# Early activation-table loads on the scalar engine, and a reordered, batched expert-routing block on the vector engine

A Trainium2 kernel in raw Bass, reviewed for correctness before it was run.

## The reference

~~~python
import math
import jax
import jax.numpy as jnp
from jax import lax
import numpy as np
D_MODEL = 1024
BATCH = 1
SEQ = 256
DEPTH = 2
PLE_DIM = 256
EPS = 1e-6
N_ATTN_HEADS = 8
N_BUCKETS = 32
MAX_DISTANCE = 128
SC_WIDTH = D_MODEL // 2
CONV_WIDTH = 3
SWA_HEADS = N_ATTN_HEADS
SWA_KV_HEADS = 2
SWA_HEAD_DIM = (D_MODEL // 2) // SWA_HEADS
SWA_WINDOW = 128
SWA_BLOCK = 128
SWA_Q_WIDTH = SWA_HEADS * SWA_HEAD_DIM
SWA_KV_WIDTH = SWA_KV_HEADS * SWA_HEAD_DIM
D_IN_EVEN = 3 * SC_WIDTH + SWA_Q_WIDTH + 2 * SWA_KV_WIDTH
MOBA_HEADS = N_ATTN_HEADS
MOBA_HEAD_DIM = D_MODEL // MOBA_HEADS
MOBA_BLOCK = 256
MOBA_TOPK = 3
MOBA_Q_CHUNK = 32
D_FF = ((8 * D_MODEL // 3 + 127) // 128) * 128
N_EXPERTS = 8
TOP_K = 2
D_FF_EXPERT = 7 * D_MODEL // 2
N_EVEN = (DEPTH + 1) // 2
N_ODD = DEPTH // 2
kernel_name = "hybrid_conv_swa_moba_moe_trunk"
def rms_norm(x, g):
    xf = x.astype(jnp.float32)
    y = xf * lax.rsqrt(jnp.mean(xf * xf, axis=-1, keepdims=True) + EPS)
    return (y * g.astype(jnp.float32)).astype(x.dtype)
def t5_bucket(dist):
    d = jnp.maximum(dist, 0).astype(jnp.int32)
    max_exact = N_BUCKETS // 2
    scaled = jnp.log(jnp.maximum(d, max_exact).astype(jnp.float32) / max_exact) / math.log(MAX_DISTANCE / max_exact)
    large = jnp.minimum(max_exact + (scaled * (N_BUCKETS - max_exact)).astype(jnp.int32), N_BUCKETS - 1)
    return jnp.where(d < max_exact, d, large)
def short_conv_mixer(b_gate, c_gate, u, conv_w):
    cu = c_gate * u
    y = lax.conv_general_dilated(
        cu, conv_w[:, None, :].astype(cu.dtype), window_strides=(1,),
        padding=[(CONV_WIDTH - 1, 0)], dimension_numbers=("NWC", "WIO", "NWC"),
        feature_group_count=cu.shape[-1])
    return b_gate * y
def sliding_window_attention(q, k, v, sinks, rel_bias):
    bsz, seq, n_h, hd = q.shape
    n_kv = k.shape[2]
    grp = n_h // n_kv
    nb = seq // SWA_BLOCK
    blk = SWA_BLOCK
    qb = q.reshape(bsz, nb, blk, n_kv, grp, hd)
    def band(t):
        tb = t.reshape(bsz, nb, blk, n_kv, hd)
        prev = jnp.concatenate([jnp.zeros_like(tb[:, :1]), tb[:, :-1]], axis=1)
        return jnp.concatenate([prev, tb], axis=2)
    kw, vw = band(k), band(v)
    logits = jnp.einsum("bnqkgd,bnjkd->bnkgqj", qb, kw,
                        preferred_element_type=jnp.float32) * (hd ** -0.5)
    qi = jnp.arange(blk)[:, None]
    kj = jnp.arange(2 * blk)[None, :]
    diff = qi - kj + blk
    kpos = jnp.arange(nb)[:, None, None] * blk - blk + kj[None]
    valid = (diff >= 0)[None] & (diff < SWA_WINDOW)[None] & (kpos >= 0)
    bias = rel_bias[t5_bucket(diff)].astype(jnp.float32)
    bias = bias.transpose(2, 0, 1).reshape(n_kv, grp, blk, 2 * blk)
    logits = jnp.where(valid[None, :, None, None], logits + bias, -jnp.inf)
    sink = jnp.broadcast_to(sinks.astype(jnp.float32).reshape(1, 1, n_kv, grp, 1, 1),
                            logits.shape[:-1] + (1,))
    probs = jax.nn.softmax(jnp.concatenate([logits, sink], axis=-1), axis=-1)[..., :-1]
    out = jnp.einsum("bnkgqj,bnjkd->bnqkgd", probs.astype(v.dtype), vw)
    return out.reshape(bsz, seq, n_h * hd)
def moba_attention(q, k, v, rel_bias):
    bsz, seq, n_h, hd = q.shape
    bs = MOBA_BLOCK
    s_pad = ((seq + bs - 1) // bs) * bs
    pad = [(0, 0), (0, s_pad - seq), (0, 0), (0, 0)]
    q, k, v = jnp.pad(q, pad), jnp.pad(k, pad), jnp.pad(v, pad)
    nblk = s_pad // bs
    topk = min(MOBA_TOPK, nblk)
    scale = hd ** -0.5
    kb = k.reshape(bsz, nblk, bs, n_h, hd)
    kmean = jnp.mean(kb.astype(jnp.float32), axis=2)
    gate = jnp.einsum("bshd,bnhd->bhsn", q.astype(jnp.float32), kmean)
    qblk = jnp.arange(s_pad) // bs
    past = jnp.arange(nblk)[None, :] < qblk[:, None]
    gate = jnp.where(past[None, None], gate, -jnp.inf)
    _, sel = lax.top_k(gate, topk)
    sel_valid = sel < qblk[None, None, :, None]
    kbh = kb.transpose(0, 3, 1, 2, 4)
    vbh = v.reshape(bsz, nblk, bs, n_h, hd).transpose(0, 3, 1, 2, 4)
    bi = jnp.arange(bsz)[:, None, None, None]
    hi = jnp.arange(n_h)[None, :, None, None]
    hi5 = jnp.arange(n_h)[None, :, None, None, None]
    qc_len = MOBA_Q_CHUNK
    n_chunks = s_pad // qc_len
    def chunk(c):
        start = c * qc_len
        qc = lax.dynamic_slice_in_dim(q, start, qc_len, axis=1)
        selc = lax.dynamic_slice_in_dim(sel, start, qc_len, axis=2)
        validc = lax.dynamic_slice_in_dim(sel_valid, start, qc_len, axis=2)
        kg = kbh[bi, hi, selc]
        vg = vbh[bi, hi, selc]
        qpos = start + jnp.arange(qc_len)
        kpos_sel = selc[..., None] * bs + jnp.arange(bs)
        d_sel = qpos[None, None, :, None, None] - kpos_sel
        l_sel = jnp.einsum("bqhd,bhqtjd->bhqtj", qc, kg,
                           preferred_element_type=jnp.float32) * scale
        l_sel = l_sel + rel_bias[t5_bucket(d_sel), hi5].astype(jnp.float32)
        l_sel = jnp.where(validc[..., None], l_sel, -jnp.inf)
        l_sel = l_sel.reshape(bsz, n_h, qc_len, topk * bs)
        own = start // bs
        ko = lax.dynamic_slice_in_dim(k, own * bs, bs, axis=1)
        vo = lax.dynamic_slice_in_dim(v, own * bs, bs, axis=1)
        d_own = qpos[:, None] - (own * bs + jnp.arange(bs))[None, :]
        l_own = jnp.einsum("bqhd,bjhd->bhqj", qc, ko,
                           preferred_element_type=jnp.float32) * scale
        l_own = l_own + rel_bias[t5_bucket(d_own)].astype(jnp.float32).transpose(2, 0, 1)[None]
        l_own = jnp.where((d_own >= 0)[None, None], l_own, -jnp.inf)
        probs = jax.nn.softmax(jnp.concatenate([l_sel, l_own], axis=-1), axis=-1).astype(v.dtype)
        p_sel, p_own = probs[..., : topk * bs], probs[..., topk * bs:]
        out = jnp.einsum("bhqj,bhqjd->bqhd", p_sel, vg.reshape(bsz, n_h, qc_len, topk * bs, hd))
        return out + jnp.einsum("bhqj,bjhd->bqhd", p_own, vo)
    outs = lax.map(chunk, jnp.arange(n_chunks))
    out = outs.transpose(1, 0, 2, 3, 4).reshape(bsz, s_pad, n_h * hd)
    return out[:, :seq]
def swiglu(x, w_gate, w_up, w_down):
    return (jax.nn.silu(x @ w_gate) * (x @ w_up)) @ w_down
def moe_swiglu(x, w_router, w_gate, w_up, w_down):
    logits = (x @ w_router).astype(jnp.float32)
    top_vals, top_idx = lax.top_k(logits, TOP_K)
    top_w = jax.nn.softmax(top_vals, axis=-1)
    gates = jnp.sum(jax.nn.one_hot(top_idx, N_EXPERTS, dtype=jnp.float32) * top_w[..., None], axis=-2)
    out = jnp.zeros_like(x)
    for e in range(N_EXPERTS):
        out = out + gates[..., e:e + 1].astype(x.dtype) * swiglu(x, w_gate[e], w_up[e], w_down[e])
    return out
def per_layer_embedding(h, p_i, g, w_gate, w_proj):
    return h + jax.nn.sigmoid(rms_norm(h, g) @ w_gate) * (p_i @ w_proj)
def setup_inputs(seed: int = 0) -> dict:
    key = jax.random.key(seed)
    ks = iter(jax.random.split(key, 40))
    f32 = jnp.float32
    def dense(shape, fan_in):
        return jax.random.normal(next(ks), shape, f32) * (fan_in ** -0.5)
    def gain(shape):
        return 1.0 + 0.05 * jax.random.normal(next(ks), shape, f32)
    return {
        "x": jax.random.normal(next(ks), (BATCH, SEQ, D_MODEL), f32),
        "p": jax.random.normal(next(ks), (DEPTH, BATCH, SEQ, PLE_DIM), f32),
        "rel_bias": 0.5 * jax.random.normal(next(ks), (N_BUCKETS, N_ATTN_HEADS), f32),
        "final_norm": gain((D_MODEL,)),
        "e_norm_mix": gain((N_EVEN, D_MODEL)),
        "e_w_in": dense((N_EVEN, D_MODEL, D_IN_EVEN), D_MODEL),
        "e_conv_w": dense((N_EVEN, CONV_WIDTH, SC_WIDTH), CONV_WIDTH),
        "e_sinks": 0.5 * jax.random.normal(next(ks), (N_EVEN, SWA_HEADS), f32),
        "e_w_out": dense((N_EVEN, SC_WIDTH + SWA_Q_WIDTH, D_MODEL), SC_WIDTH + SWA_Q_WIDTH),
        "e_norm_ffn": gain((N_EVEN, D_MODEL)),
        "e_ffn_gate": dense((N_EVEN, D_MODEL, D_FF), D_MODEL),
        "e_ffn_up": dense((N_EVEN, D_MODEL, D_FF), D_MODEL),
        "e_ffn_down": dense((N_EVEN, D_FF, D_MODEL), D_FF),
        "e_norm_ple": gain((N_EVEN, D_MODEL)),
        "e_ple_gate": dense((N_EVEN, D_MODEL, D_MODEL), D_MODEL),
        "e_ple_proj": dense((N_EVEN, PLE_DIM, D_MODEL), PLE_DIM),
        "o_norm_mix": gain((N_ODD, D_MODEL)),
        "o_w_qkv": dense((N_ODD, D_MODEL, 3 * D_MODEL), D_MODEL),
        "o_w_o": dense((N_ODD, D_MODEL, D_MODEL), D_MODEL),
        "o_norm_ffn": gain((N_ODD, D_MODEL)),
        "o_router": dense((N_ODD, D_MODEL, N_EXPERTS), D_MODEL),
        "o_exp_gate": dense((N_ODD, N_EXPERTS, D_MODEL, D_FF_EXPERT), D_MODEL),
        "o_exp_up": dense((N_ODD, N_EXPERTS, D_MODEL, D_FF_EXPERT), D_MODEL),
        "o_exp_down": dense((N_ODD, N_EXPERTS, D_FF_EXPERT, D_MODEL), D_FF_EXPERT),
        "o_norm_ple": gain((N_ODD, D_MODEL)),
        "o_ple_gate": dense((N_ODD, D_MODEL, D_MODEL), D_MODEL),
        "o_ple_proj": dense((N_ODD, PLE_DIM, D_MODEL), PLE_DIM),
    }
def reference(x, p, rel_bias, final_norm,
              e_norm_mix, e_w_in, e_conv_w, e_sinks, e_w_out,
              e_norm_ffn, e_ffn_gate, e_ffn_up, e_ffn_down,
              e_norm_ple, e_ple_gate, e_ple_proj,
              o_norm_mix, o_w_qkv, o_w_o, o_norm_ffn, o_router,
              o_exp_gate, o_exp_up, o_exp_down,
              o_norm_ple, o_ple_gate, o_ple_proj):
    bsz, seq, _ = x.shape
    splits_even = [SC_WIDTH, 2 * SC_WIDTH, 3 * SC_WIDTH, 3 * SC_WIDTH + SWA_Q_WIDTH,
                   3 * SC_WIDTH + SWA_Q_WIDTH + SWA_KV_WIDTH]
    h = x
    for i in range(DEPTH):
        j = i // 2
        if i % 2 == 0:
            z = rms_norm(h, e_norm_mix[j]) @ e_w_in[j]
            b_gate, c_gate, u, q, k, v = jnp.split(z, splits_even, axis=-1)
            a_out = short_conv_mixer(b_gate, c_gate, u, e_conv_w[j])
            b_out = sliding_window_attention(
                q.reshape(bsz, seq, SWA_HEADS, SWA_HEAD_DIM),
                k.reshape(bsz, seq, SWA_KV_HEADS, SWA_HEAD_DIM),
                v.reshape(bsz, seq, SWA_KV_HEADS, SWA_HEAD_DIM),
                e_sinks[j], rel_bias)
            h = h + jnp.concatenate([a_out, b_out], axis=-1) @ e_w_out[j]
            h = h + swiglu(rms_norm(h, e_norm_ffn[j]), e_ffn_gate[j], e_ffn_up[j], e_ffn_down[j])
            h = per_layer_embedding(h, p[i], e_norm_ple[j], e_ple_gate[j], e_ple_proj[j])
        else:
            qkv = rms_norm(h, o_norm_mix[j]) @ o_w_qkv[j]
            q, k, v = jnp.split(qkv, 3, axis=-1)
            shp = (bsz, seq, MOBA_HEADS, MOBA_HEAD_DIM)
            c_out = moba_attention(q.reshape(shp), k.reshape(shp), v.reshape(shp), rel_bias)
            h = h + c_out @ o_w_o[j]
            h = h + moe_swiglu(rms_norm(h, o_norm_ffn[j]), o_router[j],
                               o_exp_gate[j], o_exp_up[j], o_exp_down[j])
            h = per_layer_embedding(h, p[i], o_norm_ple[j], o_ple_gate[j], o_ple_proj[j])
    return rms_norm(h, final_norm)
_drawn_inputs = setup_inputs
def setup_inputs(seed=0):
    import zlib
    import numpy as np
    out = dict(_drawn_inputs(seed))
    spreads = {}
    factors = {'e_sinks': 4.742, 'o_norm_ple': 66.872, 'e_norm_ple': 3.262, 'o_norm_mix': 2.96}
    for name, (base, spread) in spreads.items():
        noise = np.random.default_rng([zlib.crc32(name.encode()), seed]).standard_normal(out[name].shape)
        drawn = base * np.exp(spread * noise) if base else spread * noise
        out[name] = jnp.asarray(drawn.astype(out[name].dtype))
    for name, factor in factors.items():
        out[name] = (out[name] * factor).astype(out[name].dtype)
    return out
~~~

## The kernel before

This version passed the check below.

Parts that the change does not touch are left out, as marked.

~~~python
from contextlib import ExitStack
import numpy as np
import concourse.bass as bass
from concourse import mybir
F32 = mybir.dt.float32
F32R = mybir.dt.float32r
I32 = mybir.dt.int32
ALU = mybir.AluOpType
ACT = mybir.ActivationFunctionType
AX = mybir.AxisListType.X
P = 128
SEQ, D, HEADS, BUCKETS, PLE = 256, 1024, 8, 32, 256
TT = SEQ // P
KC = D // P
EPS = 1e-6
HALF = 512
MASKED = -1e30
DIAGS = 3 * P
SC = D // 2
SWA_D, SWA_KV, SWA_WINDOW = 64, 2, 128
MOBA_D = D // HEADS
D_FF = 2816
PAIRS = D_FF // (2 * P)
EXPERTS, TOP_K, D_FFE = 8, 2, 3584
BLOCKS = D_FFE // HALF
EXTRA = 3
JOBS = EXPERTS + EXTRA
TILE = 2048
RAW, SPLIT = 6, 3
Q0_T, KV_T, CONV_T = 0, 2, 3
OUT0_T = 9
FFN_T = 13
PLE0_T = FFN_T + 3 * PAIRS
QK_T = PLE0_T + 5
V_T = QK_T + 8
OUT1_T = V_T + 4
PROJ1_T = OUT1_T + 4
MOE_T = PROJ1_T + 1
JOB_TILES = 6 * BLOCKS
GATE1_T = MOE_T
assert JOB_TILES % RAW == 0 and RAW % SPLIT == 0
C_IDENT, C_TRI, C_IOTA, C_ONES = 0, P, 2 * P, 3 * P
C_BEFORE = 4 * P
C_EIDX = C_BEFORE + EXPERTS * EXPERTS
C_END = C_EIDX + EXPERTS
def shape_constants():
# ... lines 47 to 50 left out
    c[:, C_ONES:C_ONES + P] = 1.0
    e = np.arange(EXPERTS)
    c[:, C_BEFORE:C_EIDX] = (e[None] < e[:, None]).reshape(-1)
    c[:, C_EIDX:C_END] = e
# ... lines 55 to 65 left out
def trunk(nc, x, p, rel_bias, final_norm, e_norm_mix, e_w_in, e_conv_w, e_sinks, e_w_out,
# ... lines 67 to 71 left out
    diag_dram = nc.dram_tensor("diag_scratch", (2, HEADS, P, DIAGS), F32, kind="Internal").ap()
    with ExitStack() as ctx:
        def sb(name, shape, dt=F32):
            return ctx.enter_context(nc.sbuf_tensor(name, shape, dt))
        def sem(name):
            return ctx.enter_context(nc.semaphore(name))
# ... lines 78 to 87 left out
        p_lo = sb("p_lo", [P, 2, 2, SEQ], F32R)
        r_raw = sb("r_raw", [P, KC, EXPERTS])
        r_hi = sb("r_hi", [P, KC, EXPERTS], F32R)
        r_lo = sb("r_lo", [P, KC, EXPERTS], F32R)
        zeros_r = sb("zeros_r", [P, P], F32R)
        gain = sb("gain", [P, 2, D])
        cst = sb("cst", [P, C_END])
        rel = sb("rel", [BUCKETS + 1, HEADS])
        bias = sb("bias", [P, HEADS, DIAGS])
# ... lines 97 to 118 left out
        v1 = work[:, 4 * D:6 * D].rearrange("p (t n) -> p t n", t=TT)
        silu = work[:, 0:HALF]
        hid = work[:, HALF:2 * HALF]
        sig = work[:, 2 * D:4 * D].rearrange("p (b n) -> p b n", b=4)
        y_sb = work[:, 2 * D:3 * D]
        pick = work[:, 3 * D:3 * D + 2 * P].rearrange("p (t s) -> p t s", t=TT)
        pick_g = work[:, 3 * D + 2 * P:3 * D + 4 * P].rearrange("p (t s) -> p t s", t=TT)
        place = work[:, 3 * D + 4 * P:3 * D + 6 * P]
        route = work[:, 4 * D:5 * D]
        hid_hi, hid_lo = m_hi[:, 0:2], m_lo[:, 0:2]
        hidT_hi = m_hi[:, 0:2].rearrange("p a (b s) -> p (a b) s", b=2)
        hidT_lo = m_lo[:, 0:2].rearrange("p a (b s) -> p (a b) s", b=2)
        jobs = sb("jobs", [P, JOBS + 1, 2, TT])
        job = sb("job", [P, 1, 2, TT])
        job_int = sb("job_int", [1, 4], I32)
        ident = cst[:, C_IDENT:C_IDENT + P]
        iota = cst[:, C_IOTA:C_IOTA + P]
        bank = [ctx.enter_context(nc.psum_tensor(f"bank{i}", [P, HALF], F32)) for i in range(8)]
        tile_loaded = [sem(f"tile_loaded{i}") for i in range(RAW)]
        hi_made, lo_made, tile_used = sem("hi_made"), sem("lo_made"), sem("tile_used")
        x_loaded, cst_loaded = sem("x_loaded"), sem("cst_loaded")
        diag_in_loaded, aux_loaded = sem("diag_in_loaded"), sem("aux_loaded")
        first_gain_loaded = sem("first_gain_loaded")
        gain_loaded = [sem("gain_loaded0"), sem("gain_loaded1")]
        diag_ready, diag_copied = sem("diag_ready"), sem("diag_copied")
        diag_stored = [sem("diag_stored0"), sem("diag_stored1")]
        bias_loaded = [sem("bias_loaded0"), sem("bias_loaded1")]
        taps_ready, taps_made = sem("taps_ready"), sem("taps_made")
        pT_ready, p_hi_made, p_lo_made = sem("pT_ready"), sem("p_hi_made"), sem("p_lo_made")
        r_hi_made, r_lo_made = sem("r_hi_made"), sem("r_lo_made")
        memsets_done = sem("memsets_done")
# ... lines 150 to 162 left out
        logits_ready, route_exp_ready, route_exp_made = sem("logits_ready"), sem("route_exp_ready"), sem("route_exp_made")
        chosen_ready, ranks_ready, jobs_ready = sem("chosen_ready"), sem("ranks_ready"), sem("jobs_ready")
        pick_made, gather_ready, xg_hi_made, xg_lo_made = sem("pick_made"), sem("gather_ready"), sem("xg_hi_made"), sem("xg_lo_made")
        job_read = sem("job_read")
# ... lines 167 to 172 left out
        def job_count(eng):
            eng.wait_ge(jobs_ready, 1)
            return eng.value_load(job_int[0:1, 3:4], min_val=EXPERTS, max_val=JOBS)
        def each_job(eng, body):
            with eng.Fori(0, EXPERTS) as j:
                body(j)
            n = job_count(eng)
            with eng.If(n > EXPERTS):
                with eng.Fori(EXPERTS, n) as j:
                    body(j)
            return n
# ... lines 184 to 198 left out
        def _(sp):
# ... lines 200 to 215 left out
            for i in range(2):
                for part, first in enumerate((SC, 2 * SC, 0)):
                    load(CONV_T + 3 * i + part, cols_of(w_in, first + i * 2 * P, 2 * P))
            for i in range(4):
# ... lines 220 to 225 left out
            with sp.Fori(0, (PAIRS - 1) // 2) as r:
                for u in range(2):
                    i = 1 + u + 2 * r
                    for part, src in enumerate((gate_v[i], up_v[i], down_v[i - 1])):
                        n = FFN_T + 2 + 3 * u + part
                        load(n + 6 * r, src, slot=n % RAW)
# ... lines 232 to 237 left out
            for i in range(4):
                load(OUT1_T + i, rows_of(o_w_o[0], i))
            load(PROJ1_T, rows_of(o_ple_proj[0], 0))
            eg = o_exp_gate[0].rearrange("e (c p) (b n) -> e b p c n", p=P, n=HALF)
            eu = o_exp_up[0].rearrange("e (c p) (b n) -> e b p c n", p=P, n=HALF)
            ed = o_exp_down[0].rearrange("e (i c p) n -> e i p c n", p=P, c=2)
            def expert(j, e):
                base = MOE_T + JOB_TILES * j
                halves = tuple(enumerate(((eg, 0), (eg, 4), (eu, 0), (eu, 4))))
                for i, (w, k) in halves:
                    load(base + i, w[e, 0, :, k:k + 4], slot=(MOE_T + i) % RAW)
# ... lines 249 to 253 left out
                for i in range(2):
                    load(base + (JOB_TILES - 2 + i), ed[e, 2 * BLOCKS - 2 + i], slot=(MOE_T + 4 + i) % RAW)
            with sp.Fori(0, EXPERTS) as j:
                expert(j, j)
            nj = job_count(sp)
            with sp.If(nj > EXPERTS):
                with sp.Fori(EXPERTS, nj) as j:
                    expert(j, sp.value_load(job_int[0:1, bass.ds(j - EXPERTS, 1)], min_val=0, max_val=EXPERTS - 1))
            for i in range(4):
                load(JOB_TILES * nj + (GATE1_T + i), rows_of(o_ple_gate[0], i), slot=(GATE1_T + i) % RAW)
# ... lines 264 to 268 left out
        def _(pool):
# ... lines 270 to 282 left out
            def store_diagonals(layer):
                pool.dma_start(diag_dram[layer], diag[:, layer * DIAGS:(layer + 1) * DIAGS].unsqueeze(1)
                               .broadcast_to((HEADS, P, DIAGS))).then_inc(diag_stored[layer], 16)
            def load_bias(layer):
                pool.wait_ge(diag_stored[layer], 16)
# ... lines 288 to 294 left out
            pool.wait_ge(negmax_ready, HEADS)
            load_bias(1)
            for i in range(2, 7):
                pool.wait_ge(xn_ready, TT * (i - 1))
                load_gain(i)
        @block.scalar
        def _(act):
            act.dma_start(gain[:, 0], bass.AP(tensor=gains[0].tensor, offset=gains[0].offset, ap=[[0, P], [1, D]]))\
               .then_inc(first_gain_loaded, 16)
            act.dma_start(cst[:, :], consts).then_inc(cst_loaded, 16)
            def split(n, slot=None, rounds=None):
                slot = n % RAW if slot is None else slot
                rounds = n // RAW if rounds is None else rounds
                act.wait_ge(tile_loaded[slot], 16 * rounds + 16)
                act.activation(w_hi[:, slot % SPLIT], raw[:, slot], ACT.Copy).then_inc(hi_made, 1)
            def step(n, slot=None, rounds=None):
                act.wait_ge(tile_used, n + 1)
                split(n + SPLIT if slot is None else None, None if slot is None else (slot + SPLIT) % RAW, rounds)
            def norm(i, between):
                for t in range(TT):
                    act.wait_ge(*((h_ready, TT * (i - 1) + t + 1) if i else (x_loaded, 32)))
                    act.activation(xn[:, t], h[:, t], ACT.Square, accum_out=ssq[:, 0, t:t + 1]).then_inc(squares_made, 1)
                if i == 6:
                    return
                between()
                for g, half, t, b in norm_groups(i):
                    act.wait_ge(xT_ready, 4 * i + g + 1)
                    act.activation(x_hi[:, 4 * half:4 * half + 4, t * P:(t + 1) * P],
                                   b[:, :].rearrange("p (c t) -> p c t", c=4), ACT.Copy).then_inc(x_hi_made, 1)
            def attention(layer, extra):
                first = layer * HEADS
                def exponentials(hd):
                    a = first + hd
                    s, st = score[:, a % 2], stat[:, a % 2]
                    act.wait_ge(negmax_ready, a + 1)
                    act.activation(s[:, 0:P], s[:, 0:P], ACT.Exp, bias=st[:, 1, 0:1], accum_out=st[:, 2, 0:1])
                    if layer == 0:
                        act.activation(st[:, 3, :], st[:, 1, :], ACT.Exp, bias=sink[:, hd:hd + 1])
                    act.activation(s[:, P:DIAGS], s[:, P:DIAGS], ACT.Exp, bias=st[:, 1, 1:2],
                                   accum_out=st[:, 2, 1:2]).then_inc(exp_made, 1)
                def output(hd):
# ... lines 336 to 348 left out
            def split_q():
                for n in range(2):
                    act.wait_ge(tile_loaded[n], 16)
                    for dst, src in zip(by_group(w_hi[:, n], True), by_group(raw[:, n], False)):
                        ins = act.activation(dst, src, ACT.Copy)
                    ins.then_inc(hi_made, 1)
            norm(0, split_q)
            split(KV_T)
            for l in range(2):
                act.wait_ge(diag_ready, l + 1)
# ... lines 359 to 376 left out
                    step(OUT0_T + hd // 2 - 2)
            def conv_tile(hd):
                step(CONV_T + hd)
                i, part = hd // 3, hd % 3
                if part == 0:
                    if i:
                        act.wait_ge(conv_made, 1)
                    act.activation(c_sb, bank[(3 * i) % 4][:, :].rearrange("p (j t) -> p j t", j=2), ACT.Copy).then_inc(c_made, 1)
                if part == 2:
                    act.wait_ge(conv_made, i + 1)
                    act.activation(m_hi[:, 2 * i:2 * i + 2], conv_a, ACT.Copy).then_inc(conv_hi_made, 1)
            conv_tile(0)
            conv_tile(1)
            attention(0, beside)
            step(OUT0_T + 2)
            norm(1, lambda: step(OUT0_T + 3))
            def ffn_up(n, i, slot, rounds):
                step(n, slot, rounds[0])
                if not isinstance(i, int):
                    act.wait_ge(hid_made, i)
                act.activation(silu, bank[0][:, :], ACT.Silu).then_inc(silu_made, 1)
                step(n + 1, (slot + 1) % RAW, rounds[1])
            def ffn_hidden(i):
                act.wait_ge(hid_made, i + 1)
                act.activation(hid_hi, hid.rearrange("p (j t) -> p j t", j=2), ACT.Copy).then_inc(hid_hi_made, 1)
            def rounds(n):
                return (n + SPLIT) // RAW
            ffn_up(FFN_T, 0, FFN_T % RAW, (rounds(FFN_T), rounds(FFN_T + 1)))
            ffn_hidden(0)
            with act.Fori(0, (PAIRS - 1) // 2) as r:
                for u in range(2):
                    n = FFN_T + 2 + 3 * u
                    ffn_up(n + 6 * r, 1 + u + 2 * r, n % RAW, (rounds(n) + r, rounds(n + 1) + r))
                    step(n + 2 + 6 * r, (n + 2) % RAW, rounds(n + 2) + r)
                    ffn_hidden(1 + u + 2 * r)
            def sigmoids():
                for b in range(4):
                    act.activation(sig[:, b], bank[4 + b][:, :], ACT.Sigmoid).then_inc(sig_made, 1)
            norm(2, lambda: step(PLE0_T - 1))
            for i in range(4):
                step(PLE0_T + i)
            act.wait_ge(tile_used, PLE0_T + 5)
            sigmoids()
            norm(3, lambda: split(PLE0_T + 4 + SPLIT))
            for i in range(8):
                step(QK_T + i)
                dst = (q1T if i < 4 else k1T)[:, 2 * (i % 4):2 * (i % 4) + 2]
                act.activation(dst, bank[i % 4][:, :].rearrange("p (j t) -> p j t", j=2), ACT.Copy).then_inc(qkv1_made, 1)
            def beside1(hd):
                i = hd
                if hd >= 4:
                    if hd != 6:
                        step(OUT1_T + (0, 1, None, 2)[hd - 4])
                    return
                step(V_T + i)
                act.activation(v1[:, :, i * 2 * P:(i + 1) * 2 * P],
                               bank[i][:, :].rearrange("p (t n) -> p t n", t=TT), ACT.Copy).then_inc(qkv1_made, 1)
            attention(1, beside1)
            norm(4, lambda: step(OUT1_T + 3))
            act.wait_ge(route_exp_ready, 1)
            for t in range(TT):
                act.activation(route[:, 32 + 8 * t:40 + 8 * t], route[:, 8 * t:8 * t + 8], ACT.Exp,
                               bias=route[:, 24 + t:25 + t]).then_inc(route_exp_made, 1)
            step(PROJ1_T)
            for b in range(4):
                act.activation(proj1[:, b], bank[b][:, :], ACT.Copy).then_inc(proj_made, 1)
            def gathered(j):
                act.wait_ge(gather_ready, j + 1)
                for half in range(2):
                    act.activation(x_hi[:, 4 * half:4 * half + 4, 0:P],
                                   bank[4 + half][:, :].rearrange("p (c t) -> p c t", c=4), ACT.Copy).then_inc(xg_hi_made, 1)
            def expert(j):
                done = JOB_TILES * j
                def st(k, b=None):
                    n = MOE_T + k
                    r = (n + SPLIT) // RAW + (JOB_TILES // RAW) * j
                    if b is None:
                        step(n + done, n % RAW, r)
                    else:
                        step(n + done + 6 * b, n % RAW, r + b)
                def silu_of():
                    act.activation(silu, bank[0][:, :], ACT.Silu).then_inc(e_silu_made, 1)
                def hidT_of(b):
                    act.wait_ge(hidT_ready, BLOCKS * j + b + 1)
# ... lines 461 to 468 left out
                act.activation(place, bank[3][:, 0:2 * P], ACT.Copy).then_inc(place_made, 1)
                with act.Fori(1, BLOCKS) as b:
                    st(-2, b)
                    st(-1, b)
                    silu_of()
                    for k in range(4):
                        st(k, b)
                    hidT_of(b)
                gathered(j + 1)
                st(JOB_TILES - 2)
                st(JOB_TILES - 1)
                for half in range(2):
                    act.activation(y_sb[:, half * HALF:(half + 1) * HALF], bank[6 + half][:, :], ACT.Copy).then_inc(y_made, 1)
            gathered(0)
            nj = each_job(act, expert)
            norm(5, lambda: None)
            n = GATE1_T + JOB_TILES * nj
            step(n, GATE1_T % RAW, (GATE1_T + SPLIT) // RAW + (JOB_TILES // RAW) * nj)
            act.wait_ge(tile_used, n + 4)
            sigmoids()
            norm(6, None)
        PASSES = ((0, 1), (1, 0), (0, 0))
        @block.tensor
        def _(pe):
            def three(dst, stat_hl, mov_hl, start, stop, tick=None):
                for i, (a, b) in enumerate(PASSES):
                    mm = pe.matmul(dst, stat_hl[a], mov_hl[b], start=start and i == 0, stop=stop and i == 2)
                if tick is not None:
                    mm.then_inc(tick, 1)
            def w_tile(slot, n):
                return [w[:, slot % SPLIT].rearrange("p (c n) -> p c n", n=n) for w in (w_hi, w_lo)]
            def both(pair, *at):
                return [t[at] for t in pair]
            XHL, MHL = (x_hi, x_lo), (m_hi, m_lo)
            ALL = slice(None)
# ... lines 504 to 585 left out
            pe.wait_ge(aux_loaded, 80)
            pe.transpose(bank[6][:, 0:12], taps, cst[0:12, C_IDENT:C_IDENT + 12]).then_inc(taps_ready, 1)
            pe.wait_ge(taps_made, 1)
            for l in range(2):
# ... lines 590 to 629 left out
            HHL = (hid_hi, hid_lo)
# ... lines 631 to 660 left out
            acc_down(PLE0_T - 1, HHL, PLE0_T - 1, True)
            def gate(i, n, at):
                norm(i)
                pe.wait_ge(x_lo_made, 4 * i + 4)
# ... lines 665 to 771 left out
        def _(ve):
            steps = [0]
            def link(ins):
                ins.then_inc(vec_step, 1)
                steps[0] += 1
                ve.wait_ge(vec_step, steps[0])
            def split(n, slot=None):
                slot = n % RAW if slot is None else slot % RAW
                ve.wait_ge(hi_made, n + 1)
                ve.tensor_tensor(w_lo[:, slot % SPLIT], raw[:, slot], w_hi[:, slot % SPLIT], ALU.subtract).then_inc(lo_made, 1)
            def norm(i, between=None):
# ... lines 783 to 792 left out
                for t in range(TT):
                    ve.scalar_tensor_tensor(out=xn[:, t], in0=h[:, t], scalar=rstd[:, t:t + 1], in1=gain[:, i % 2],
                                            op0=ALU.mult, op1=ALU.mult).then_inc(xn_ready, 1)
                if i == 6:
                    return
# ... lines 798 to 804 left out
            def add_banks(first):
                for t in range(TT):
                    for half in range(2):
                        at = h[:, t, half * HALF:(half + 1) * HALF]
                        ins = ve.tensor_tensor(at, at, bank[first + 2 * t + half][:, :], ALU.add)
                    ins.then_inc(h_ready, 1)
            def attention(layer, scale, extra):
                first = layer * HEADS
                def maxima(hd):
# ... lines 814 to 826 left out
                    else:
                        ve.tensor_scalar(st[:, 1, :], st[:, 0, :], -1.0, None, ALU.mult).then_inc(negmax_ready, 1)
                def output(hd):
                    ve.wait_ge(oT_hi_made, first + hd + 1)
# ... lines 831 to 833 left out
                for hd in range(HEADS):
# ... lines 835 to 842 left out
                    ve.tensor_scalar(s[:, 0:P], s[:, 0:P], st[:, 4, 0:1], None, ALU.mult)
                    ve.tensor_scalar(s[:, P:DIAGS], s[:, P:DIAGS], st[:, 4, 1:2], None, ALU.mult).then_inc(probs_ready, 1)
                    extra(hd)
                    if hd:
# ... lines 847 to 851 left out
            def split_q(n):
                ve.wait_ge(hi_made, n + 1)
                for dst, src, hi in zip(by_group(w_lo[:, n], True), by_group(raw[:, n], False), by_group(w_hi[:, n], True)):
                    ins = ve.tensor_tensor(dst, src, hi, ALU.subtract)
                ins.then_inc(lo_made, 1)
            norm(0, lambda: split_q(0))
            split_q(1)
            split(KV_T)
            for i in range(2):
                split(SPLIT + i)
            for l in range(2):
                ve.wait_ge(p_hi_made, l + 1)
# ... lines 864 to 869 left out
            ve.wait_ge(memsets_done, 2)
            split(SPLIT + 2)
            def beside(hd):
                if hd < 4:
                    conv_tile(hd + 2)
                elif hd % 2:
                    split(OUT0_T + hd // 2 - 2 + SPLIT)
            def conv_tile(hd):
                i, part = hd // 3, hd % 3
                ve.wait_ge(tile_used, CONV_T + hd + 1)
                ps = bank[hd % 4][:, :].rearrange("p (j t) -> p j t", j=2)
                if part == 1:
                    ve.wait_ge(c_made, i + 1)
                    link(ve.tensor_tensor(cu[:, 2 * i:2 * i + 2, 2:SEQ + 2], c_sb, ps, ALU.mult))
                    for tap in range(3):
                        for j in range(2):
                            src, w = cu[:, 2 * i + j, tap:tap + SEQ], conv_w[:, 4 * tap + 2 * i + j:4 * tap + 2 * i + j + 1]
                            if tap == 0:
                                ins = ve.tensor_scalar(conv_y[:, j], src, w, None, ALU.mult)
                            else:
                                ins = ve.scalar_tensor_tensor(out=conv_y[:, j], in0=src, scalar=w, in1=conv_y[:, j],
                                                              op0=ALU.mult, op1=ALU.add)
                        link(ins)
                if part == 2:
                    ve.tensor_tensor(conv_a, conv_y, ps, ALU.mult).then_inc(conv_made, 1)
                    ve.wait_ge(conv_hi_made, i + 1)
                    ve.tensor_tensor(m_lo[:, 2 * i:2 * i + 2], conv_a, m_hi[:, 2 * i:2 * i + 2], ALU.subtract)\
                        .then_inc(conv_lo_made, 1)
                split(CONV_T + hd + SPLIT)
            conv_tile(0)
            conv_tile(1)
            attention(0, SWA_D ** -0.5, beside)
            split(OUT0_T + 2 + SPLIT)
            ve.wait_ge(tile_used, OUT0_T + 4)
            add_banks(0)
            norm(1)
            split(OUT0_T + 3 + SPLIT)
            def hidden(n, i):
                ve.wait_ge(tile_used, n + 1)
                ve.wait_ge(silu_made, i + 1)
                if not isinstance(i, int):
                    ve.wait_ge(hid_lo_made, i)
                ve.tensor_tensor(hid, silu, bank[1][:, :], ALU.mult).then_inc(hid_made, 1)
            def hidden_lo(i):
                ve.wait_ge(hid_hi_made, i + 1)
                ve.tensor_tensor(hid_lo, hid.rearrange("p (j t) -> p j t", j=2), hid_hi, ALU.subtract).then_inc(hid_lo_made, 1)
            split(FFN_T + SPLIT)
            hidden(FFN_T + 1, 0)
            split(FFN_T + 1 + SPLIT)
            hidden_lo(0)
            with ve.Fori(0, (PAIRS - 1) // 2) as r:
                for u in range(2):
                    n = FFN_T + 2 + 3 * u
                    i = 1 + u + 2 * r
                    split(n + SPLIT + 6 * r, n + SPLIT)
                    hidden(n + 1 + 6 * r, i)
                    split(n + 1 + SPLIT + 6 * r, n + 1 + SPLIT)
                    split(n + 2 + SPLIT + 6 * r, n + 2 + SPLIT)
                    hidden_lo(i)
            ve.wait_ge(tile_used, PLE0_T)
            add_banks(4)
            def embed(l, proj):
                for t in range(TT):
                    for half in range(2):
                        b = 2 * t + half
                        ve.wait_ge(sig_made, 4 * l + b + 1)
                        ve.tensor_tensor(sig[:, b], sig[:, b], proj(b), ALU.mult).then_inc(gated_made, 1)
                    for half in range(2):
                        b = 2 * t + half
                        ve.wait_ge(gated_made, 4 * l + b + 1)
                        at = h[:, t, half * HALF:(half + 1) * HALF]
                        ins = ve.tensor_tensor(at, at, sig[:, b], ALU.add)
                    ins.then_inc(h_ready, 1)
            norm(2)
            for i in range(-1, 4):
                split(PLE0_T + i + SPLIT)
            embed(0, lambda b: bank[b][:, :])
            norm(3)
            split(PLE0_T + 4 + SPLIT)
            for i in range(8):
                split(QK_T + i + SPLIT)
            def beside1(hd):
                if hd < 4:
                    split(V_T + hd + SPLIT)
                elif hd != 6:
                    split(OUT1_T + (0, 1, None, 2)[hd - 4] + SPLIT)
            attention(1, MOBA_D ** -0.5, beside1)
            ve.wait_ge(tile_used, OUT1_T + 4)
            add_banks(0)
            norm(4)
            split(OUT1_T + 3 + SPLIT)
            E = EXPERTS
            R = lambda a, n: route[:, a:a + n]
            logit = R(0, 16).rearrange("p (t e) -> p t e", t=TT)
            top, negtop = R(16, 2), R(24, 2)
            ex = R(32, 16).rearrange("p (t e) -> p t e", t=TT)
            rank = R(48, 16).rearrange("p (t e) -> p t e", t=TT)
            chosen = R(64, 16).rearrange("p (t e) -> p t e", t=TT)
            gate = R(80, 16).rearrange("p (t e) -> p t e", t=TT)
            pos1 = R(96, 16).rearrange("p (t e) -> p t e", t=TT)
            den, rden = R(112, 2), R(114, 2)
            over, orank, is_o = R(116, 8), R(124, 8), R(132, 8)
            sums, eid = R(140, 4), R(144, 4)
            tmp = R(160, 64).rearrange("p (e f) -> p e f", e=E)
            tmp2 = R(224, 64).rearrange("p (e f) -> p e f", e=E)
            tmp3 = R(288, 16).rearrange("p (t e) -> p t e", t=TT)
            before = cst[:, C_BEFORE:C_EIDX].rearrange("p (e f) -> p e f", e=E)
            eidx = cst[:, C_EIDX:C_END]
            ve.wait_ge(logits_ready, 1)
            link(ve.tensor_copy(logit, bank[4][:, 0:2 * E].rearrange("p (t e) -> p t e", t=TT)))
            link(ve.tensor_reduce(top, logit, AX, ALU.max))
            ve.tensor_scalar(negtop, top, -1.0, None, ALU.mult).then_inc(route_exp_ready, 1)
            for t in range(TT):
                mine = logit[:, t].unsqueeze(2).broadcast_to((P, E, E))
                other = logit[:, t].unsqueeze(1).broadcast_to((P, E, E))
                ve.tensor_tensor(tmp, other, mine, ALU.is_gt)
                link(ve.tensor_tensor(tmp2, other, mine, ALU.is_equal))
                link(ve.tensor_tensor(tmp2, tmp2, before, ALU.mult))
                link(ve.tensor_tensor(tmp, tmp, tmp2, ALU.add))
                link(ve.tensor_reduce(rank[:, t], tmp, AX, ALU.add))
            ve.tensor_scalar(chosen, rank, TOP_K - 0.5, None, ALU.is_lt).then_inc(chosen_ready, 1)
            ve.wait_ge(chosen_ready, 1)
            ve.wait_ge(route_exp_made, 2)
            link(ve.tensor_tensor(ex, ex, chosen, ALU.mult))
            link(ve.tensor_reduce(den, ex, AX, ALU.add))
            link(ve.reciprocal(rden, den))
            for t in range(TT):
                link(ve.tensor_scalar(gate[:, t], ex[:, t], rden[:, t:t + 1], None, ALU.mult))
            ve.wait_ge(ranks_ready, 1)
            link(ve.scalar_tensor_tensor(out=pos1, in0=bank[5][:, 0:2 * E].rearrange("p (t e) -> p t e", t=TT),
                                         scalar=1.0, in1=chosen, op0=ALU.add, op1=ALU.mult))
            for t in range(TT):
                ve.tensor_scalar(jobs[:, 0:E, 0, t], pos1[:, t], -1.0, None, ALU.add)
                ve.tensor_copy(jobs[:, 0:E, 1, t], gate[:, t])
            link(ve.tensor_scalar(over, bank[5][:, 2 * E:3 * E], P + 0.5, None, ALU.is_gt))
            link(ve.tensor_tensor(tmp, before, over.unsqueeze(1).broadcast_to((P, E, E)), ALU.mult))
            ve.tensor_reduce(orank, tmp, AX, ALU.add)
            link(ve.tensor_reduce(eid[:, 3:4], over, AX, ALU.add))
            link(ve.tensor_scalar(eid[:, 3:4], eid[:, 3:4], float(EXPERTS), None, ALU.add))
            for o in range(EXTRA):
                link(ve.scalar_tensor_tensor(out=is_o, in0=orank, scalar=float(o), in1=over, op0=ALU.is_equal, op1=ALU.mult))
                link(ve.tensor_tensor(tmp3[:, 0], is_o, eidx, ALU.mult))
                link(ve.tensor_reduce(eid[:, o:o + 1], tmp3[:, 0], AX, ALU.add))
                for t in range(TT):
                    link(ve.tensor_tensor(tmp3[:, 0], is_o, pos1[:, t], ALU.mult))
                    link(ve.tensor_tensor(tmp3[:, 1], is_o, gate[:, t], ALU.mult))
                    link(ve.tensor_reduce(sums[:, 0:2], tmp3, AX, ALU.add))
                    ve.tensor_scalar(jobs[:, E + o, 0, t:t + 1], sums[:, 0:1], -1.0 - P, None, ALU.add)
                    link(ve.tensor_copy(jobs[:, E + o, 1, t:t + 1], sums[:, 1:2]))
            link(ve.memset(jobs[:, JOBS], -1.0))
            ve.tensor_copy(job_int[:, :], eid[0:1, :]).then_inc(jobs_ready, 1)
            split(PROJ1_T + SPLIT)
            def picks(j):
                ve.tensor_copy(job[:, :, :, :], jobs[:, bass.ds(j, 1), :, :]).then_inc(job_read, 1)
                ve.wait_ge(job_read, j + 1)
                for t in range(TT):
                    ve.tensor_scalar(pick_g[:, t], iota, job[:, 0, 0, t:t + 1], job[:, 0, 1, t:t + 1], ALU.is_equal, ALU.mult)
                for t in range(TT):
                    ins = ve.tensor_scalar(pick[:, t], iota, job[:, 0, 0, t:t + 1], None, ALU.is_equal)
                ins.then_inc(pick_made, 1)
            def gathered(j):
                for half in range(2):
                    ve.wait_ge(xg_hi_made, 2 * j + (half + 1))
                    at = x_lo[:, 4 * half:4 * half + 4, 0:P]
                    ve.tensor_tensor(at, bank[4 + half][:, :].rearrange("p (c t) -> p c t", c=4),
                                     x_hi[:, 4 * half:4 * half + 4, 0:P], ALU.subtract).then_inc(xg_lo_made, 1)
            def scattered(j, last=False):
                for q in range(4):
                    ve.wait_ge(scatter_ready, 4 * j + (q + 1))
                    at = h[:, q // 2, (q % 2) * HALF:(q % 2 + 1) * HALF]
                    ins = ve.tensor_tensor(at, at, bank[2 + q][:, :], ALU.add)
                    if not last:
                        ins.then_inc(scatter_added, 1)
                    elif q % 2:
                        ins.then_inc(h_ready, 1)
            def expert(j):
                def lo(k, b=None):
                    n = MOE_T + k + SPLIT
                    split(n + JOB_TILES * j if b is None else n + JOB_TILES * j + 6 * b, n)
                def hidden_of(k, b, looped):
                    n = MOE_T + k + 1 + JOB_TILES * j
                    ve.wait_ge(tile_used, n + 6 * b if looped else n)
                    ve.wait_ge(e_silu_made, BLOCKS * j + b + 1)
                    ve.tensor_tensor(hid, silu, bank[1][:, :], ALU.mult).then_inc(e_hid_made, 1)
                def hidT_of(b):
                    ve.wait_ge(hidT_hi_made, BLOCKS * j + b + 1)
# ... lines 1056 to 1060 left out
                lo(3)
                scattered(j)
                hidT_of(0)
                ve.wait_ge(place_made, j + 2)
                picks(j + 1)
                with ve.Fori(1, BLOCKS) as b:
                    for k in range(-2, 1):
                        lo(k, b)
                    hidden_of(1, b, True)
                    for k in range(1, 4):
                        lo(k, b)
                    hidT_of(b)
                gathered(j + 1)
                lo(JOB_TILES - 2)
                lo(JOB_TILES - 1)
            ve.wait_ge(jobs_ready, 1)
            ve.memset(y_sb[:, 0:HALF], 0.0).then_inc(y_made, 1)
            ve.memset(y_sb[:, HALF:D], 0.0).then_inc(y_made, 1)
            ve.memset(place, 0.0).then_inc(place_made, 1)
            picks(0)
            gathered(0)
            nj = each_job(ve, expert)
            scattered(nj, last=True)
            norm(5)
            split(GATE1_T + SPLIT + JOB_TILES * nj, GATE1_T + SPLIT)
            embed(1, lambda b: proj1[:, b])
            norm(6)
_INS = ["x", "p", "rel_bias", "final_norm", "e_norm_mix", "e_w_in", "e_conv_w", "e_sinks", "e_w_out",
        "e_norm_ffn", "e_ffn_gate", "e_ffn_up", "e_ffn_down", "e_norm_ple", "e_ple_gate", "e_ple_proj",
        "o_norm_mix", "o_w_qkv", "o_w_o", "o_norm_ffn", "o_router", "o_exp_gate", "o_exp_up", "o_exp_down",
        "o_norm_ple", "o_ple_gate", "o_ple_proj"]
def kernel(**inputs):
    import concourse.bacc as _bacc
    from concourse.bass_utils import run_bass_kernel_spmd as _run
    nc = _bacc.Bacc("TRN2", target_bir_lowering=False, num_devices=1)
# ... lines 1096 to 1098 left out
    args = [nc.dram_tensor(n, a.shape, mybir.dt.from_np(a.dtype), kind="ExternalInput").ap() for n, a in arrays.items()]
    out = nc.dram_tensor("out_0", (1, SEQ, D), F32, kind="ExternalOutput").ap()
# ... lines 1101 to 1104 left out
~~~

## The change

The change takes two delays off the critical path. On the scalar engine, one-element activations named `load_table` bring in the Silu, Sigmoid or Exp table while the engine would otherwise wait, so the first real use does not pay for the load. On the vector engine, the first job's selection matrices are built as soon as the eight regular jobs are known, so the first gather can start early. The bookkeeping for overflow jobs follows behind that gather, with its per-overflow loops folded into a few wider instructions.

~~~diff
--- before.py
+++ after.py
@@ -130,8 +130,9 @@
         hidT_lo = m_lo[:, 0:2].rearrange("p a (b s) -> p (a b) s", b=2)
         jobs = sb("jobs", [P, JOBS + 1, 2, TT])
         job = sb("job", [P, 1, 2, TT])
         job_int = sb("job_int", [1, 4], I32)
+        table_probe = sb("table_probe", [1, 5])
         ident = cst[:, C_IDENT:C_IDENT + P]
         iota = cst[:, C_IOTA:C_IOTA + P]
         bank = [ctx.enter_context(nc.psum_tensor(f"bank{i}", [P, HALF], F32)) for i in range(8)]
         tile_loaded = [sem(f"tile_loaded{i}") for i in range(RAW)]
@@ -306,8 +307,10 @@
                 slot = n % RAW if slot is None else slot
                 rounds = n // RAW if rounds is None else rounds
                 act.wait_ge(tile_loaded[slot], 16 * rounds + 16)
                 act.activation(w_hi[:, slot % SPLIT], raw[:, slot], ACT.Copy).then_inc(hi_made, 1)
+            def load_table(use, function):
+                act.activation(table_probe[:, use:use + 1], cst[0:1, 0:1], function)
             def step(n, slot=None, rounds=None):
                 act.wait_ge(tile_used, n + 1)
                 split(n + SPLIT if slot is None else None, None if slot is None else (slot + SPLIT) % RAW, rounds)
             def norm(i, between):
@@ -388,8 +391,9 @@
             conv_tile(0)
             conv_tile(1)
             attention(0, beside)
             step(OUT0_T + 2)
+            load_table(0, ACT.Silu)
             norm(1, lambda: step(OUT0_T + 3))
             def ffn_up(n, i, slot, rounds):
                 step(n, slot, rounds[0])
                 if not isinstance(i, int):
@@ -414,10 +418,12 @@
                     act.activation(sig[:, b], bank[4 + b][:, :], ACT.Sigmoid).then_inc(sig_made, 1)
             norm(2, lambda: step(PLE0_T - 1))
             for i in range(4):
                 step(PLE0_T + i)
+            load_table(1, ACT.Sigmoid)
             act.wait_ge(tile_used, PLE0_T + 5)
             sigmoids()
+            load_table(2, ACT.Exp)
             norm(3, lambda: split(PLE0_T + 4 + SPLIT))
             for i in range(8):
                 step(QK_T + i)
                 dst = (q1T if i < 4 else k1T)[:, 2 * (i % 4):2 * (i % 4) + 2]
@@ -436,8 +442,9 @@
             act.wait_ge(route_exp_ready, 1)
             for t in range(TT):
                 act.activation(route[:, 32 + 8 * t:40 + 8 * t], route[:, 8 * t:8 * t + 8], ACT.Exp,
                                bias=route[:, 24 + t:25 + t]).then_inc(route_exp_made, 1)
+            load_table(3, ACT.Silu)
             step(PROJ1_T)
             for b in range(4):
                 act.activation(proj1[:, b], bank[b][:, :], ACT.Copy).then_inc(proj_made, 1)
             def gathered(j):
@@ -480,8 +487,9 @@
                 for half in range(2):
                     act.activation(y_sb[:, half * HALF:(half + 1) * HALF], bank[6 + half][:, :], ACT.Copy).then_inc(y_made, 1)
             gathered(0)
             nj = each_job(act, expert)
+            load_table(4, ACT.Sigmoid)
             norm(5, lambda: None)
             n = GATE1_T + JOB_TILES * nj
             step(n, GATE1_T % RAW, (GATE1_T + SPLIT) // RAW + (JOB_TILES // RAW) * nj)
             act.wait_ge(tile_used, n + 4)
@@ -967,13 +975,15 @@
             chosen = R(64, 16).rearrange("p (t e) -> p t e", t=TT)
             gate = R(80, 16).rearrange("p (t e) -> p t e", t=TT)
             pos1 = R(96, 16).rearrange("p (t e) -> p t e", t=TT)
             den, rden = R(112, 2), R(114, 2)
-            over, orank, is_o = R(116, 8), R(124, 8), R(132, 8)
-            sums, eid = R(140, 4), R(144, 4)
+            over, orank, eid = R(116, 8), R(124, 8), R(144, 4)
+            is_o = R(320, EXTRA * E).rearrange("p (o e) -> p o e", o=EXTRA)
+            eid_terms = R(352, EXTRA * E).rearrange("p (o e) -> p o e", o=EXTRA)
+            terms = R(384, 4 * EXTRA * E).rearrange("p (q t o e) -> p q t o e", q=2, t=TT, o=EXTRA)
+            sums = R(512, 4 * EXTRA).rearrange("p (q t o) -> p q t o", q=2, t=TT)
             tmp = R(160, 64).rearrange("p (e f) -> p e f", e=E)
             tmp2 = R(224, 64).rearrange("p (e f) -> p e f", e=E)
-            tmp3 = R(288, 16).rearrange("p (t e) -> p t e", t=TT)
             before = cst[:, C_BEFORE:C_EIDX].rearrange("p (e f) -> p e f", e=E)
             eidx = cst[:, C_EIDX:C_END]
             ve.wait_ge(logits_ready, 1)
             link(ve.tensor_copy(logit, bank[4][:, 0:2 * E].rearrange("p (t e) -> p t e", t=TT)))
@@ -999,27 +1009,9 @@
             link(ve.scalar_tensor_tensor(out=pos1, in0=bank[5][:, 0:2 * E].rearrange("p (t e) -> p t e", t=TT),
                                          scalar=1.0, in1=chosen, op0=ALU.add, op1=ALU.mult))
             for t in range(TT):
                 ve.tensor_scalar(jobs[:, 0:E, 0, t], pos1[:, t], -1.0, None, ALU.add)
-                ve.tensor_copy(jobs[:, 0:E, 1, t], gate[:, t])
-            link(ve.tensor_scalar(over, bank[5][:, 2 * E:3 * E], P + 0.5, None, ALU.is_gt))
-            link(ve.tensor_tensor(tmp, before, over.unsqueeze(1).broadcast_to((P, E, E)), ALU.mult))
-            ve.tensor_reduce(orank, tmp, AX, ALU.add)
-            link(ve.tensor_reduce(eid[:, 3:4], over, AX, ALU.add))
-            link(ve.tensor_scalar(eid[:, 3:4], eid[:, 3:4], float(EXPERTS), None, ALU.add))
-            for o in range(EXTRA):
-                link(ve.scalar_tensor_tensor(out=is_o, in0=orank, scalar=float(o), in1=over, op0=ALU.is_equal, op1=ALU.mult))
-                link(ve.tensor_tensor(tmp3[:, 0], is_o, eidx, ALU.mult))
-                link(ve.tensor_reduce(eid[:, o:o + 1], tmp3[:, 0], AX, ALU.add))
-                for t in range(TT):
-                    link(ve.tensor_tensor(tmp3[:, 0], is_o, pos1[:, t], ALU.mult))
-                    link(ve.tensor_tensor(tmp3[:, 1], is_o, gate[:, t], ALU.mult))
-                    link(ve.tensor_reduce(sums[:, 0:2], tmp3, AX, ALU.add))
-                    ve.tensor_scalar(jobs[:, E + o, 0, t:t + 1], sums[:, 0:1], -1.0 - P, None, ALU.add)
-                    link(ve.tensor_copy(jobs[:, E + o, 1, t:t + 1], sums[:, 1:2]))
-            link(ve.memset(jobs[:, JOBS], -1.0))
-            ve.tensor_copy(job_int[:, :], eid[0:1, :]).then_inc(jobs_ready, 1)
-            split(PROJ1_T + SPLIT)
+                link(ve.tensor_copy(jobs[:, 0:E, 1, t], gate[:, t]))
             def picks(j):
                 ve.tensor_copy(job[:, :, :, :], jobs[:, bass.ds(j, 1), :, :]).then_inc(job_read, 1)
                 ve.wait_ge(job_read, j + 1)
                 for t in range(TT):
@@ -1072,13 +1064,32 @@
                     hidT_of(b)
                 gathered(j + 1)
                 lo(JOB_TILES - 2)
                 lo(JOB_TILES - 1)
-            ve.wait_ge(jobs_ready, 1)
+            picks(0)
+            split(PROJ1_T + SPLIT)
             ve.memset(y_sb[:, 0:HALF], 0.0).then_inc(y_made, 1)
             ve.memset(y_sb[:, HALF:D], 0.0).then_inc(y_made, 1)
             ve.memset(place, 0.0).then_inc(place_made, 1)
-            picks(0)
+            link(ve.tensor_scalar(over, bank[5][:, 2 * E:3 * E], P + 0.5, None, ALU.is_gt))
+            link(ve.tensor_tensor(tmp, before, over.unsqueeze(1).broadcast_to((P, E, E)), ALU.mult))
+            ve.tensor_reduce(orank, tmp, AX, ALU.add)
+            link(ve.tensor_reduce(eid[:, 3:4], over, AX, ALU.add))
+            for o in range(EXTRA):
+                ins = ve.scalar_tensor_tensor(out=is_o[:, o], in0=orank, scalar=float(o), in1=over, op0=ALU.is_equal, op1=ALU.mult)
+            link(ins)
+            link(ve.tensor_scalar(eid[:, 3:4], eid[:, 3:4], float(EXPERTS), None, ALU.add))
+            link(ve.tensor_tensor(eid_terms, is_o, eidx.unsqueeze(1).broadcast_to((P, EXTRA, E)), ALU.mult))
+            for q, of in enumerate((pos1, gate)):
+                for t in range(TT):
+                    ins = ve.tensor_tensor(terms[:, q, t], is_o, of[:, t].unsqueeze(1).broadcast_to((P, EXTRA, E)), ALU.mult)
+            link(ins)
+            ve.tensor_reduce(eid[:, 0:EXTRA], eid_terms, AX, ALU.add)
+            link(ve.tensor_reduce(sums, terms, AX, ALU.add))
+            ve.tensor_scalar(jobs[:, E:JOBS, 0].rearrange("p o t -> p t o"), sums[:, 0], -1.0 - P, None, ALU.add)
+            ve.tensor_copy(jobs[:, E:JOBS, 1].rearrange("p o t -> p t o"), sums[:, 1])
+            link(ve.memset(jobs[:, JOBS], -1.0))
+            ve.tensor_copy(job_int[:, :], eid[0:1, :]).then_inc(jobs_ready, 1)
             gathered(0)
             nj = each_job(ve, expert)
             scattered(nj, last=True)
             norm(5)
~~~

## The check

The check is the build for the chip, then a run in the instruction-level simulator with its race detector on. The run must end, and the outputs must be finite and agree with the reference within bounds. The ways it can end:

A. it passes
B. a data race: two accesses to the same memory (SBUF, PSUM or DRAM) that nothing orders, a PSUM bank conflict among them
C. a semaphore race: a wait that different increments can meet, or an increment or clear that is not ordered with a wait and can change what the wait sees
D. deadlock or hang: instructions wait on each other for ever, whether the build finds the cycle, the simulator stops, or the run times out
E. NaN or inf turns up in an output or on the way
F. wrong values: finite, but they differ from the reference by more than the check allows
G. a read of memory that was never written or still holds another tile's data, or an access out of bounds
H. the build refuses the kernel: no space, an operand or instruction that the hardware rules do not allow, or a check of the builder such as low-precision accumulation
I. the chip stops the program with an error

## The review, before the run

**Bank 5, the place that deserves the least trust.** The rank matmuls leave two results in bank 5. Columns 0:16 hold positions, which `pos1` reads. Columns 16:24 hold expert totals, read by `over`: `ve.tensor_scalar(over, bank[5][:, 2 * E:3 * E], P + 0.5, ...)`.

The same bank receives the first gather. Both `gathered` bodies read `bank[4 + half]`, so half 1 is bank 5, all 512 columns.

Before the change, the `over` read came before `picks(0)`. The `pick_made` increment at the end of `picks(0)` therefore also told PE that bank 5 was free. After the change the vector order is:

1. `pos1` reads bank 5 and is linked.
2. `picks(0)` raises `pick_made` to 1.
3. `split(PROJ1_T + SPLIT)` and three memsets run, raising `lo_made`, `y_made` and `place_made`.
4. `over` reads bank 5, columns 16:24.
5. `jobs_ready` rises, then `gathered(0)` runs.

Every semaphore PE could plausibly await for gather 0 has risen by step 3. After step 4 the vector engine raises only `vec_step`, which is its own, then `jobs_ready` and later `xg_lo_made`. The shared `each_job` waits on `jobs_ready` only after the first eight jobs. `xg_lo_made` follows the gather itself. The PE body is not shown, but the diff leaves it alone, and it had no earlier need for another wait.

Timing makes the overlap real. In the old order the split preceded `picks(0)`. That split needs ACT's `step(PROJ1_T)`, which waits for PE's `tile_used`, so PE must run PROJ1 before gather 0. In the new order, `pick_made` is raised before that split, and the gather can start. The vector engine still has to wait for ACT's 2048-element split, then do its own subtraction and the memsets, before it reaches `over`.

PE's write and the `over` read touch the same bytes with nothing ordering them. ACT's `gathered(0)` read of bank 5 can also coincide with it. The Trainium skill's PSUM page says two engines in one bank and quadrant collide even at disjoint columns, and that a matmul write there must be guarded by a semaphore.

If the gather lands first, `over` compares gathered activations with 128.5. With about 64 tokens per expert on average, the result would often still be zero. Final values may therefore look right, and the race detector is the likelier reporter.

**Overflow arithmetic: safe.** `is_o`, `eid_terms`, `terms` and `sums` occupy route columns 320:344, 352:376, 384:480 and 512:524. They are disjoint from each other and from `tmp` and `tmp2`, and inside the 1024 columns. Each is written before it is read. Dependent groups are separated by a `link` on the last writer; `orank` is covered by the link on the next reduction, as before.

**Shapes.** The reduction goes from [P,2,2,3,8] to [P,2,2,3] on contiguous data. Four free dimensions carry a small build risk. `jobs[:, E:JOBS, 0]` rearranged to `p t o` matches `sums[:, 0]`.

**`jobs`: safe.** Columns 0:E are linked before `picks(0)`. The extra rows and the terminator are linked before `jobs_ready` and before any looped `picks`.

**Deadlock: none found.** `picks(0)` needs only its own `job_read`. The split needs PE's PROJ1 and ACT's step, neither of which needs `jobs_ready`. Increment counts for `pick_made`, `y_made`, `place_made` and `lo_made` are unchanged.

**Memsets: safe.** `y_sb`, `pick`, `pick_g` and `place` do not overlap. The old k1T contents are dead after the OUT1 wait. The removed `jobs_ready` wait was a wait of the vector engine on itself.

**Table loads: safe.** Each use writes its own column of `table_probe`, which nobody reads. The input is `cst[0, 0]`, which is 1.0, so results are finite. By then ACT has followed PE work that needs `cst`. The 20 bytes per partition should fit.

Chances: A 5%, B 87%, C 1%, D 1%, E 0.5%, F 2%, G 1%, H 2%, I 0.5%.

Forecast: B.

## The result

The version failed with a data race.

~~~text
PsumBankConflict: PSUM bank conflict (core 0): PE WRITE(bank5) and the earlier DVE READ(bank5) both use PSUM bank 5, partitions 0-31, and nothing orders them: the earlier instruction is DVE instruction #397 and engine PE is only synchronized with DVE instructions through #392. Two engines may not access one 2048-byte PSUM bank within the same 32-partition quadrant at the same time, reads included and whether or not their bytes overlap (here partitions 0-127 on DVE and 0-127 on PE): the bank is one single-ported RAM per partition and the hardware does not arbitrate. On trn2 the NEFF runs to completion and NRT reports TRAINIUM_NC_ERROR_TYPE_PSUM_COLLISION (NRT_EXEC_COMPLETED_WITH_ERR, code 1004), a colliding read can return corrupted data and a colliding Activation or DVE write is mostly dropped; measured for every pairing of a PE write, an Activation read or write and a DVE read or write in one block, clean across quadrants and across banks. Order the two with a semaphore wait, or put them on different banks. (neuron-cc's scheduler fences such pairs, in a pass concourse does not run; Tile serializes the accesses to each PSUM bank.)
Prior Instruction I-4951 : DVE TensorScalarPtr out=[dt.float32@work_set+4212:[[6144, 128], [1, 8]]] in=[dt.float32@bank5_set+16:[[512, 128], [1, 8]], 128.5] op0=AluOpType.is_gt reverse0=False op1=AluOpType.bypass reverse1=False apply_transpose=False is_tensor_scalar_addr=False is_scalar_tensor_tensor=False is_tensor_tensor_scan=False negate_second_output=False  update:S[vec_step]++1
Current Instruction I-3492 :  PE Matmult out=[dt.float32@bank5_set:[[512, 128], [1, 128]]] in=[dt.float32@work_set+3072:[[6144, 128], [1, 128]], dt.float32@xn_set+512:[[2048, 128], [1, 128]]] start_tensor_calc=True stop_tensor_calc=False tile_size=(128, 128) tile_position=(0, 0) 
~~~

## The repair

A later version passed the same check. Against the failing version:

~~~diff
--- before.py
+++ after.py
@@ -1000,18 +1000,19 @@
             ve.tensor_scalar(chosen, rank, TOP_K - 0.5, None, ALU.is_lt).then_inc(chosen_ready, 1)
             ve.wait_ge(chosen_ready, 1)
             ve.wait_ge(route_exp_made, 2)
             link(ve.tensor_tensor(ex, ex, chosen, ALU.mult))
             link(ve.tensor_reduce(den, ex, AX, ALU.add))
             link(ve.reciprocal(rden, den))
             for t in range(TT):
                 link(ve.tensor_scalar(gate[:, t], ex[:, t], rden[:, t:t + 1], None, ALU.mult))
             ve.wait_ge(ranks_ready, 1)
+            ve.tensor_scalar(over, bank[5][:, 2 * E:3 * E], P + 0.5, None, ALU.is_gt)
             link(ve.scalar_tensor_tensor(out=pos1, in0=bank[5][:, 0:2 * E].rearrange("p (t e) -> p t e", t=TT),
                                          scalar=1.0, in1=chosen, op0=ALU.add, op1=ALU.mult))
             for t in range(TT):
                 ve.tensor_scalar(jobs[:, 0:E, 0, t], pos1[:, t], -1.0, None, ALU.add)
                 link(ve.tensor_copy(jobs[:, 0:E, 1, t], gate[:, t]))
             def picks(j):
                 ve.tensor_copy(job[:, :, :, :], jobs[:, bass.ds(j, 1), :, :]).then_inc(job_read, 1)
                 ve.wait_ge(job_read, j + 1)
                 for t in range(TT):
@@ -1064,19 +1065,18 @@
                     hidT_of(b)
                 gathered(j + 1)
                 lo(JOB_TILES - 2)
                 lo(JOB_TILES - 1)
             picks(0)
             split(PROJ1_T + SPLIT)
             ve.memset(y_sb[:, 0:HALF], 0.0).then_inc(y_made, 1)
             ve.memset(y_sb[:, HALF:D], 0.0).then_inc(y_made, 1)
             ve.memset(place, 0.0).then_inc(place_made, 1)
-            link(ve.tensor_scalar(over, bank[5][:, 2 * E:3 * E], P + 0.5, None, ALU.is_gt))
             link(ve.tensor_tensor(tmp, before, over.unsqueeze(1).broadcast_to((P, E, E)), ALU.mult))
             ve.tensor_reduce(orank, tmp, AX, ALU.add)
             link(ve.tensor_reduce(eid[:, 3:4], over, AX, ALU.add))
             for o in range(EXTRA):
                 ins = ve.scalar_tensor_tensor(out=is_o[:, o], in0=orank, scalar=float(o), in1=over, op0=ALU.is_equal, op1=ALU.mult)
             link(ins)
             link(ve.tensor_scalar(eid[:, 3:4], eid[:, 3:4], float(EXPERTS), None, ALU.add))
             link(ve.tensor_tensor(eid_terms, is_o, eidx.unsqueeze(1).broadcast_to((P, EXTRA, E)), ALU.mult))
             for q, of in enumerate((pos1, gate)):
~~~

## Which parts matter

Each of these was run through the same check:

- only the part of the repair at lines 1009 to 1009 (from `link(ve.scalar_tensor_tensor(out=pos1, in0=bank[5][:, 0:2 * E].rearran`) of the failing version: failed with a data race, as before

## Why

**The fault.** The expert totals sit in `bank[5]`, columns 16:24, beside the positions in columns 0:16. The first gather writes the same bank: the ACT `gathered` body reads its result from `bank[4 + half]`.

The failing version reads the totals too late for that. On the vector engine, `picks(0)` comes first and ends with `ins.then_inc(pick_made, 1)`. After it come `split(PROJ1_T + SPLIT)`, three memsets, and only then

`link(ve.tensor_scalar(over, bank[5][:, 2 * E:3 * E], P + 0.5, None, ALU.is_gt))`.

**The message fits these lines.**
- The DVE output `work_set+4212` is `route` column 116 (4 × 1024 + 116), which is `over`. The input `bank5_set+16` with eight elements is the totals.
- One PE operand, `work_set+3072`, is 3 × 1024, where `pick` starts. The matmul writes 128 columns of bank 5 from column 0. It is a gather, and its bytes include columns 16:24.
- PE is synchronised with DVE through #392, and the read is #397. Counting back without the waits, #397 is `over`, #396 to #394 are the memsets, #393 is the subtraction in `split`, and #392 is the last `pick` instruction, the one that raises `pick_made`.

So on this count PE's newest news from DVE was that the selection matrices were ready. The `over` instruction raises only `vec_step`, on which DVE itself waits. `jobs_ready` rises later still, but PE waits on it only after the first eight jobs, so it does not order this pair.

The version before was safe because `over` was read before `picks(0)`. There `pick_made` told PE both that the matrices were built and that bank 5 had been read. The reorder kept the first meaning and lost the second.

**The repair.** It moves one line. `over` is now computed right after `ve.wait_ge(ranks_ready, 1)`, beside the `pos1` read of the same bank. The vector engine then passes the `link` on `pos1` and the linked `jobs` copies before `picks(0)` raises `pick_made`. The wait that PE already has therefore covers both DVE reads of the ranks in bank 5. This is a real order and a cure; it does not merely silence the check.

The move has two halves, and both count. With only the early line added, the run failed with a data race as before, because the late read was still in place. Deleting the late line alone was not run; by the code it would leave `over` unwritten before it is used.

The added line carries no `link` of its own. The next instruction does, and the two linked `jobs` copies also precede the first use of `over`.

**Not involved.** The `load_table` calls, the batched `is_o`, `eid_terms`, `terms` and `sums`, the later `jobs_ready`, and the early `picks(0)` all remain in the version that passed.

**Not settled.**
- PE's wait before the gather is in lines left out above. That it is `pick_made` rests on the instruction count.
- The tool calls the DVE read the earlier access, so the run does not show the gather overtaking it.
- Whether the outputs would have been wrong was not shown.

## On a chip

Yes, it could do harm on a chip. The Trainium skill's PSUM page says the hardware does not arbitrate two engines in one bank and quadrant: a read that coincides with a matmul write raises `PSUM_COLLISION` (status 1004) and can return wrong data, and the tool message says the same. If the gather landed wholly first, `over` would compare gathered activations with 128.5; that follows from the code and was not run.

## The review in hindsight

The review found the fault and chose the right letter. The deciding step was to ask what else the old order had guaranteed: "The `pick_made` increment at the end of `picks(0)` therefore also told PE that bank 5 was free." It then listed the semaphores raised before and after the `over` read and argued that nothing raised after the read could hold back gather 0. That was inferred without sight of the PE body, and the message bears it out: on the count above, PE had seen DVE only up to the end of `picks(0)`.

One sentence goes further than the evidence. "Timing makes the overlap real" argues that the gather can start while DVE waits on the split. The message names the DVE read as the earlier access, so the run does not show that overlap. The missing order alone was enough for the detector.

## What to carry to other kernels

When work is moved past an instruction that raises a semaphore, list every earlier access which that increment was covering, not only the data it is named after. Here `pick_made` also released a PSUM bank, and a read moved behind it lost its protection. Two results that share a PSUM bank should both be read before the signal that lets another engine write the bank. When such a read is moved earlier, the late copy must go too: adding the early read alone still failed.
